# A change to a kernel

A Trainium2 kernel in Tile. Each change is traced through the code before it is run; then its result is given, and at the end why.

## The inputs

From the reference program:

~~~python
D_MODEL = 1024
BATCH = 1
SEQ = 1024
DEPTH = 1
GRID_W = 64
CTX_LEN = 256
H_A = 8
KV_A = 2
G_A = H_A // KV_A
DH_A = 64
WINDOW = 128
BLOCK = 128
BAND = BLOCK + 2 * WINDOW
H_B = 8
NOPE_B = 64
ROPE_B = 32
V_B = 64
Q_RANK = 384
KV_RANK = 256
MLA_SCALE = (NOPE_B + ROPE_B) ** -0.5
W_QA = H_A * DH_A
W_KA = KV_A * DH_A
W_VA = KV_A * DH_A
IN_WIDTHS = (W_QA, W_KA, W_VA, Q_RANK, KV_RANK, ROPE_B)
IN_DIM = sum(IN_WIDTHS)
SPLIT_POINTS = tuple(int(v) for v in np.cumsum(IN_WIDTHS)[:-1])
MIX_DIM = H_A * DH_A + H_B * V_B
N_EXPERTS = 16
CAP_FACTOR = 2
D_FF = 512
ROPE_BASE = 10000.0
EPS = 1e-6
kernel_name = "hybrid_swa_mla_ec_moe_dit"
_drawn_inputs = setup_inputs
def setup_inputs(seed: int = 0) -> dict:
    key = jax.random.key(seed)
    ks = jax.random.split(key, 20)
    f32 = jnp.float32
    L = DEPTH
    def nrm(k, shape, scale):
        return jax.random.normal(k, shape, f32) * scale
    return {
        "x": nrm(ks[0], (BATCH, SEQ, D_MODEL), 1.0),
        "c": nrm(ks[1], (BATCH, D_MODEL), 1.0),
        "ctx": nrm(ks[2], (BATCH, CTX_LEN, D_MODEL), 1.0),
        "c_ctx": nrm(ks[3], (D_MODEL,), 1.0),
        "w_mod": nrm(ks[4], (L, D_MODEL, 6 * D_MODEL), 0.5 * D_MODEL ** -0.5),
        "b_mod": nrm(ks[5], (L, 6 * D_MODEL), 0.01),
        "norm_attn": 1.0 + nrm(ks[6], (L, D_MODEL), 0.02),
        "norm_ffn": 1.0 + nrm(ks[7], (L, D_MODEL), 0.02),
        "w_in": nrm(ks[8], (L, D_MODEL, IN_DIM), D_MODEL ** -0.5),
        "sink": nrm(ks[9], (L, H_A), 0.5),
        "q_norm": 1.0 + nrm(ks[10], (L, Q_RANK), 0.02),
        "kv_norm": 1.0 + nrm(ks[11], (L, KV_RANK), 0.02),
        "w_q_up": nrm(ks[12], (L, Q_RANK, H_B * (NOPE_B + ROPE_B)), Q_RANK ** -0.5),
        "w_kv_up": nrm(ks[13], (L, KV_RANK, H_B * (NOPE_B + V_B)), KV_RANK ** -0.5),
        "w_out": nrm(ks[14], (L, MIX_DIM, D_MODEL), MIX_DIM ** -0.5),
        "w_router": nrm(ks[15], (L, D_MODEL, N_EXPERTS), D_MODEL ** -0.5),
        "w_gate": nrm(ks[16], (L, N_EXPERTS, D_MODEL, D_FF), D_MODEL ** -0.5),
        "w_up": nrm(ks[17], (L, N_EXPERTS, D_MODEL, D_FF), D_MODEL ** -0.5),
        "w_down": nrm(ks[18], (L, N_EXPERTS, D_FF, D_MODEL), D_FF ** -0.5),
        "norm_final": 1.0 + nrm(ks[19], (D_MODEL,), 0.02),
    }
def setup_inputs(seed=0):
    import zlib
    import numpy as np
    out = dict(_drawn_inputs(seed))
    spreads = {}
    factors = {'ctx': 3.433,
     'b_mod': 8.0,
     'norm_attn': 8.0,
     'norm_ffn': 8.0,
     'sink': 8.0,
     'q_norm': 8.0,
     'kv_norm': 8.0,
     'w_q_up': 3.516,
     'norm_final': 2.836}
    for name, (base, spread) in spreads.items():
        noise = np.random.default_rng([zlib.crc32(name.encode()), seed]).standard_normal(out[name].shape)
        drawn = base * np.exp(spread * noise) if base else spread * noise
        out[name] = __import__('jax').numpy.asarray(drawn.astype(out[name].dtype))
    for name, factor in factors.items():
        out[name] = (out[name] * factor).astype(out[name].dtype)
    return out
~~~

## The kernel

This version passes the check below. Parts that the changes do not touch are left out, as marked.

~~~python
from contextlib import ExitStack
import numpy as np
import concourse.bass as bass
import concourse.tile as tile
from concourse import mybir
from concourse._compat import with_exitstack
from concourse.masks import make_identity
F32 = mybir.dt.float32
F32R = mybir.dt.float32r
BF = mybir.dt.bfloat16
I32 = mybir.dt.int32
AF = mybir.ActivationFunctionType
OP = mybir.AluOpType
AX = mybir.AxisListType
PSUM = bass.MemoryType.PSUM
DRAM = bass.MemoryType.DRAM
D = 1024
S = 1024
CL = 256
NT = 8
NCT = 2
NK = NT + NCT
WIN = 1440
HA = 8
HB = 8
SC_A = 0.125
SC_B = 96 ** -0.5
NE = 16
CAP = 128
DFF = 512
EPS = 1e-6
NEG = -1e30
def f32(ap):
    return ap.bitcast(F32)
def row(src, off, n, parts):
    return bass.AP(tensor=src.tensor, offset=src.offset + off, ap=[[0, parts], [1, n]])
@with_exitstack
def tile_backbone(ctx: ExitStack, tc, x, c, ctxt, c_ctx, w_mod, b_mod, norm_attn, norm_ffn, w_in,
                  sink, q_norm, kv_norm, w_q_up, w_kv_up, w_out, w_router, w_gate, w_up, w_down,
                  norm_final, rope_a, rope_b, out):
    nc = tc.nc
    ctx.enter_context(tc.manual_schedule())
    xr = x.rearrange("b s d -> (b s) d")
    cr = ctxt.rearrange("b s d -> (b s) d")
    wmr = w_mod.rearrange("l d e -> (l d) e")
    winr = w_in.rearrange("l d e -> (l d) e")
    outr = out.rearrange("b s d -> (b s) d")
    class Pool:
        def __init__(self, name, side="left", space=None):
            kw = dict(name=name, bufs=1, side=side, reuse_waits="tile")
            if space is not None:
                kw["space"] = space
            self.g = tc.tile_pool(**kw)
            self.p = self.g.__enter__()
        def tile(self, shape, dt, name, bufs=1, tag=None):
            return self.p.tile(shape, dt, name=name, tag=tag or name, bufs=bufs)
        def close(self):
            self.g.__exit__(None, None, None)
    act = nc.scalar
    dve = nc.vector
    pool = nc.gpsimd
    pe = nc.tensor
    def copy(eng, o, i, scale=None):
        if eng is act:
            if scale is None:
                act.activation(o, i, AF.Copy)
            else:
                act.activation(o, i, AF.Copy, scale=scale)
        else:
            eng.tensor_copy(o, i)
    def split(hi_eng, lo_eng, hi, lo, src):
        copy(hi_eng, hi, src)
        lo_eng.tensor_sub(lo, src, f32(hi))
    dram = Pool("dram", space=DRAM)
    h2d = dram.tile([S, D + NE], F32, "h2d")
    accd = dram.tile([S, D], F32, "accd")
    mixd = dram.tile([D, S], F32, "mixd")
    rcd = dram.tile([HA + HB, S], F32, "rcd")
    mrd = dram.tile([2, 2 * D], F32, "mrd")
    modd = dram.tile([4, D], F32, "modd")
    con = Pool("con")
    ident = con.tile([128, 128], F32, "ident")
    make_identity(nc, ident)
    identb = con.tile([128, 128], BF, "identb")
    dve.tensor_copy(identb, ident)
    vc = con.tile([128, 21], F32, "vc")
    cs = con.tile([128, 2, 8], F32, "cs")
    vr = con.tile([21, 128], F32, "vr")
# ... lines 89 to 92 left out
    sinkb = con.tile([128, HA], F32, "sinkb")
    nc.sync.dma_start(out=sinkb, in_=row(sink, 0, HA, 128))
    sink8 = con.tile([128, HA], F32, "sink8")
    ones = con.tile([128, 128], F32, "ones")
    dve.memset(ones, 1.0)
    neghalf = con.tile([128, 1], F32, "neghalf")
    pool.memset(neghalf, -0.5)
    def rstd_of(p, ss, n):
        r = p.tile([128, 1], F32, "rstd", bufs=4)
        pool.tensor_scalar(r, ss, 1.0 / n, EPS, op0=OP.mult, op1=OP.add)
        pool.tensor_tensor(out=r, in0=r, in1=neghalf, op=OP.pow)
        return r
    p1b = Pool("p1b")
    cq = p1b.tile([128, NT, 384], F32, "cq")
    ckv = p1b.tile([128, NK, 256], F32, "ckv")
    kr = p1b.tile([128, NK, 32], F32, "kr")
    ra = p1b.tile([128, NT, 128], F32, "ra")
    rb = p1b.tile([128, NT, 64], F32, "rb")
    p1a = Pool("p1a", side="right")
    qa = p1a.tile([128, NT, 512], F32, "qa")
    ka = p1a.tile([128, NK, 128], F32, "ka")
    va = p1a.tile([128, NK, 128], F32, "va")
    mq = p1a.tile([128, 3, 128], F32, "mq")
    mlr = p1a.tile([128, 2, 128], BF, "mlr")
    ph1 = Pool("ph1")
    shb = ph1.tile([128, D], F32, "shb")
    scb = ph1.tile([128, D], F32, "scb")
    ph1b = Pool("ph1b")
    psa = Pool("psa", space=PSUM)
    def bank(tag, shape=(128, 512)):
        return psa.tile(list(shape), F32, tag, bufs={"s": 3, "x": 2, "m": 3}[tag])
    qaf = qa.rearrange("p t e -> p (t e)")
    brow, mr = qaf[0:1, 0:2 * D], qaf[0:2, 2 * D:4 * D]
    nc.sync.dma_start(out=brow, in_=row(b_mod, 0, 2 * D, 1))
    nc.sync.dma_start(out=scb, in_=row(norm_attn, 0, D, 128))
    pst = bank("m", (128, 21))
    pe.transpose(pst, vr, ident[:21, :21])
    act.activation(vc, pst, AF.Copy)
    csv = cs.rearrange("p a k -> p (a k)")
    act.activation(csv, vc[:, 0:16], AF.Exp, scale=-1.0)
    dve.tensor_scalar(csv, csv, 1.0, None, op0=OP.add)
    dve.reciprocal(csv, csv)
    dve.tensor_mul(csv, csv, vc[:, 0:16])
    psm = [bank(t, (2, 512)) for t in ("s", "s", "s", "x")]
    xts = {}
    def load_x(t):
        xt = ph1.tile([128, D], F32, "xt", bufs=2)
        src = xr[t * 128:(t + 1) * 128] if t < NT else cr[(t - NT) * 128:(t - NT + 1) * 128]
        nc.sync.dma_start(out=xt, in_=src)
        xts[t] = xt
    for n in range(4):
        pe.matmul(psm[n], ones[0:1, 0:2], brow[:, n * 512:(n + 1) * 512], start=True, stop=False)
    for k in range(8):
        wm = ph1b.tile([128, 2 * D], F32, "wm", bufs=3, tag="big")
        nc.sync.dma_start(out=wm, in_=wmr[k * 128:(k + 1) * 128, 0:2 * D])
        for n in range(4):
            pe.matmul(psm[n], cs[:, :, k], wm[:, n * 512:(n + 1) * 512], start=False, stop=(k == 7))
        if k in (3, 5):
            load_x((k - 3) // 2)
    for n in range(4):
        copy((act, dve)[n % 2], mr[:, n * 512:(n + 1) * 512], psm[n])
    for o in (D, 0):
        for n in range(2):
            pb = bank("m")
            pe.matmul(pb, ident[:2, 0:1].to_broadcast([2, 128]),
                      mr[:, o + n * 512:o + (n + 1) * 512], start=True, stop=True)
            sl = slice(n * 512, (n + 1) * 512)
            if o:
                dve.scalar_tensor_tensor(scb[:, sl], pb, 1.0, scb[:, sl], op0=OP.add, op1=OP.mult)
            else:
                act.activation(shb[:, sl], pb, AF.Copy)
    phw = Pool("phw", side="right")
    wih, wil = [], []
    for k in range(8):
        st = ph1b.tile([128, 2 * D], F32, "wst", bufs=3, tag="big")[:, :WIN]
        nc.sync.dma_start(out=st, in_=winr[k * 128:(k + 1) * 128])
        h_ = phw.tile([128, WIN], F32R, f"wih{k}")
        l_ = phw.tile([128, WIN], F32R, f"wil{k}")
        split(act, dve, h_, l_, st)
        wih.append(h_)
        wil.append(l_)
    nc.sync.dma_start(out=mrd, in_=mr)
    nc.sync.dma_start(out=ra, in_=rope_a)
    nc.sync.dma_start(out=rb, in_=rope_b)
    def late_consts():
        pool.memset(mq, 0.0)
        pool.affine_select(out=mq[:, 0], in_=mq[:, 0], pattern=[[1, 128]], compare_op=OP.is_ge, fill=NEG,
                           base=0, channel_multiplier=-1)
        pool.affine_select(out=mq[:, 2], in_=mq[:, 2], pattern=[[-1, 128]], compare_op=OP.is_ge, fill=NEG,
                           base=0, channel_multiplier=1)
        dve.tensor_copy(mlr[:, 0], mq[:, 2])
        dve.tensor_copy(mlr[:, 1], mq[:, 0])
        dve.tensor_scalar(sink8, sinkb, 1.0 / SC_A, None, op0=OP.mult)
    hT = {}
    def front(t):
        if t == NT:
            nab = ph1b.tile([128, D], F32, "h", bufs=2)
            nc.sync.dma_start(out=nab, in_=row(norm_attn, 0, D, 128))
            nc.sync.dma_start(out=scb, in_=mrd[1:2, D:].to_broadcast([128, D]))
            nc.sync.dma_start(out=shb, in_=mrd[1:2, 0:D].to_broadcast([128, D]))
            dve.scalar_tensor_tensor(scb, scb, 1.0, nab, op0=OP.add, op1=OP.mult)
        xt = xts.pop(t)
        ss = ph1b.tile([128, 1], F32, "ss", bufs=2)
        h = ph1b.tile([128, D], F32, "h", bufs=2)
        act.activation(h, xt, AF.Square, accum_out=ss)
        r = rstd_of(ph1b, ss, D)
        dve.scalar_tensor_tensor(h, xt, r, scb, op0=OP.mult, op1=OP.mult)
        pool.tensor_add(h, h, shb)
        hb = ph1b.tile([128, 2, 8, 128], F32R, "hb", bufs=3, tag="big")
        hT[t] = (h, hb[:, 0], hb[:, 1])
    def trans(t):
        h, hh, hl = hT[t]
        for b in range(2):
            pt = bank("m").rearrange("p (a b) -> p a b", a=4)
            for j in range(4):
                kk = 4 * b + j
                pe.transpose(pt[:, j], h[:, kk * 128:(kk + 1) * 128], ident)
            split(act, dve, hh[:, 4 * b:4 * b + 4], hl[:, 4 * b:4 * b + 4], pt)
    def rope(dst, src, tab, w, nh, eng):
        n = w // 4
        t1 = ph1b.tile([128, 512], F32, "rt1")[:, :nh * w]
        t2 = ph1b.tile([128, 512], F32, "rt2")[:, :nh * w]
        s3 = src
        v = lambda a: a.rearrange("p (h w) -> p h w", w=w)
        dve.tensor_mul(v(t1), s3, tab[:, None, 0:w].to_broadcast([128, nh, w]))
        v5 = lambda a: a.rearrange("p h (a c n) -> p h a c n", a=2, c=2)
        s5 = v5(s3)
        t5 = v5(v(t2))
        sn = tab[:, w:2 * w].rearrange("p (a c n) -> p a c n", a=2, c=2)
        for cc in range(2):
            dve.tensor_mul(t5[:, :, :, cc], s5[:, :, :, 1 - cc],
                           sn[:, None, :, cc].to_broadcast([128, nh, 2, n]))
        eng.tensor_add(dst, v(t1), v(t2))
    def proj(t):
        h, hh, hl = hT[t]
        lat = t < NT
        groups = [(0, 512), (512, 512), (1024, 416)] if lat else [(512, 256), (1152, 288)]
        ps = [bank(g) for g in (("s", "s", "s") if t % 2 == 0 else ("x", "x", "m"))[:len(groups)]]
        for k in range(8):
            for m, (st, mv) in enumerate(((hh, wih), (hh, wil), (hl, wih))):
                for (o, n), p in zip(groups, ps):
                    pe.matmul(p[:, :n], st[:, k], mv[k][:, o:o + n], start=(k == 0 and m == 0),
                              stop=(k == 7 and m == 2))
        return ps
    def evac(t, ps):
        lat = t < NT
        kt = t + NCT if lat else t - NT
        pk = ps[1] if lat else ps[0]
        pz = ps[2] if lat else ps[1]
        act.activation(va[:, kt], pk[:, 128:256], AF.Copy)
        junk = ph1b.tile([128, 640], F32, "junk")
        ss = ph1b.tile([128, 4], F32, "ss2", bufs=2)
        o = 128 if lat else 0
        act.activation(junk[:, 0:256], pz[:, o:o + 256], AF.Square, accum_out=ss[:, 0:1])
        rk = rstd_of(ph1b, ss[:, 0:1], 256)
        if lat:
            act.activation(junk[:, 256:512], pk[:, 256:512], AF.Square, accum_out=ss[:, 1:2])
            act.activation(junk[:, 512:640], pz[:, 0:128], AF.Square, accum_out=ss[:, 2:3])
            pool.tensor_add(ss[:, 3:4], ss[:, 1:2], ss[:, 2:3])
            rq = rstd_of(ph1b, ss[:, 3:4], 384)
            rope(qa[:, t].rearrange("p (h w) -> p h w", w=64),
                 ps[0].rearrange("p (h w) -> p h w", w=64), ra[:, t], 64, 8, pool)
            rope(ka[:, kt].rearrange("p (h w) -> p h w", w=64),
                 pk[:, 0:128].rearrange("p (h w) -> p h w", w=64), ra[:, t], 64, 2, pool)
            rope(kr[:, kt].rearrange("p (h w) -> p h w", w=32),
                 pz[:, 384:416].rearrange("p (h w) -> p h w", w=32), rb[:, t], 32, 1, dve)
            act.activation(cq[:, t, 0:256], pk[:, 256:512], AF.Copy, scale=rq)
            act.activation(cq[:, t, 256:384], pz[:, 0:128], AF.Copy, scale=rq)
        else:
            act.activation(ka[:, kt], pk[:, 0:128], AF.Copy)
            act.activation(kr[:, kt], pz[:, 256:288], AF.Copy)
        act.activation(ckv[:, kt], pz[:, o:o + 256], AF.Copy, scale=rk)
    front(0)
    trans(0)
    load_x(2)
    front(1)
    late_consts()
    for t in range(NK):
        if t + 1 < NK:
            trans(t + 1)
        ps = proj(t)
        if t + 3 < NK:
            load_x(t + 3)
        if t + 2 < NK:
            front(t + 2)
        evac(t, ps)
    phw.close()
    ph1b.close()
    ph1.close()
    wst = Pool("wst")
    wq = wst.tile([128, 3, 768], F32, "wq")
    nc.sync.dma_start(out=wq, in_=w_q_up.rearrange("l (k p) e -> p (l k) e", p=128))
    wkv = wst.tile([128, 2, 1024], F32, "wkv")
    nc.sync.dma_start(out=wkv, in_=w_kv_up.rearrange("l (k p) e -> p (l k) e", p=128))
    def finish_steps(pl, h, ou, a_row):
        st = {}
        def s0():
            l8 = pl.tile([128, 8], F32, "l8", bufs=3)
            nc.sync.dma_start(out=l8, in_=ou[64:65, :])
            st["l"] = l8
            if a_row is not None:
                n8 = pl.tile([128, 8], F32, "n8", bufs=3)
                nc.sync.dma_start(out=n8, in_=f32(a_row))
                st["n"] = n8
        def s1():
            l8 = st["l"]
            if a_row is not None:
                e8 = pl.tile([128, 8], F32, "e8", bufs=3)
                act.activation(e8, st["n"], AF.Exp, scale=SC_A, bias=sinkb[:, h:h + 1])
                dve.tensor_add(l8, l8, e8)
            dve.reciprocal(l8, l8)
            hh = h if a_row is not None else HA + h
            nc.sync.dma_start(out=rcd[hh:hh + 1].rearrange("a (p j) -> (a p) j", j=8), in_=l8)
            r = pl.tile([64, S], F32, "rbc", bufs=2)
            nc.sync.dma_start(out=r, in_=rcd[hh:hh + 1].to_broadcast([64, S]))
            st["r"] = r
        def s2():
            hh = h if a_row is not None else HA + h
            pool.tensor_mul(ou[0:64], ou[0:64], st["r"])
            nc.sync.dma_start(out=mixd[hh * 64:(hh + 1) * 64, :], in_=ou[0:64])
        return [s0, s1, s2]
    class Runner:
        def __init__(self):
            self.at = {}
            self.u = 0
        def add(self, u, f):
            self.at.setdefault(u, []).append(f)
        def run(self, units, emit_s, emit_pv, la):
            n = len(units)
            st = {}
            for u in range(n + la):
                self.u = u
                for f in self.at.pop(u, []):
                    f()
                if u < n:
                    st[u] = emit_s(u, units[u])
                if u >= la:
                    emit_pv(u - la, units[u - la], st.pop(u - la))
            for u in sorted(self.at):
                for f in self.at[u]:
                    f()
            self.at = {}
    def softmax_parts(pl, ps, n, scale):
        pf = pl.tile([128, 512], F32, "pf", bufs=2)
        ph = pl.tile([128, 512], F32R, "ph", bufs=4)
        lo = pl.tile([128, 512], F32R, "pl", bufs=4)
        act.activation(ph[:, :n], ps[:, :n], AF.Exp, scale=scale)
        act.activation(pf[:, :n], ps[:, :n], AF.Exp, scale=scale)
        return pf, ph, lo
    mac = Pool("mac")
    macc = [mac.tile([128, D], F32, f"macc{j}") for j in range(4)]
    for j in range(4):
        pool.memset(macc[j], 0.0)
        nc.sync.dma_start(out=macc[j][0:1, :], in_=row(b_mod, (2 + j) * D, D, 1))
    pend = []
    def mod_acc():
        k, j, wm = pend.pop(0)
        dve.scalar_tensor_tensor(macc[j], wm, cs[:, 0, k:k + 1], macc[j], op0=OP.mult, op1=OP.add)
    def mod_step(k, j):
        wm = mac.tile([128, D], F32, "wm2", bufs=2)
        nc.sync.dma_start(out=wm, in_=wmr[k * 128:(k + 1) * 128, (2 + j) * D:(3 + j) * D])
        pend.append((k, j, wm))
        if len(pend) > 1:
            mod_acc()
    pa = Pool("pa")
    kst, k1t = [], []
    for g in range(2):
        kst.append(pa.tile([128, NK * 128], F32R, f"ks{g}"))
        k1t.append(pa.tile([65, NK * 128], F32R, f"k1{g}"))
        dve.tensor_copy(k1t[g][64:65, :], ones[0:1, 0:1].to_broadcast([1, NK * 128]))
    vah = pa.tile([128, NK, 2, 130], F32R, "vah")
# ... lines 364 to 373 left out
        sl = slice(t0 * 128, t1 * 128)
# ... lines 375 to 381 left out
    QA = {}
    def prep_a(pair):
# ... lines 384 to 387 left out
        def alloc():
            for h in hs:
                q2[h] = pa.tile([128, S], F32R, "q2", bufs=4)
                ql[h] = pa.tile([65, S], F32R, "ql", bufs=4)
                QA[h] = (q2[h], ql[h])
                mx[h] = pa.tile([128, 8, 2], F32, "mx", bufs=4)
            nm["v"] = pa.tile([128, 16], F32, "nm", bufs=2)
# ... lines 395 to 409 left out
        def mxc(h, t):
            pm = bank("m").rearrange("p (a b) -> p a b", a=2)
            for j in range(2):
                pe.matmul(pm[:, j], q2[h][0:64, (t + j) * 128:(t + j + 1) * 128], kst[g][0:64, 0:256],
                          start=True, stop=True)
            dve.tensor_reduce(out=mx[h][:, t:t + 2, 0], in_=pm, axis=AX.X, op=OP.max)
        def mxb(h, t):
            j0, j1 = max(t - 1, 0), min(t + 2, NT)
            n = (j1 - j0) * 128
            pm = bank("m")
            pe.matmul(pm[:, :n], q2[h][0:64, t * 128:(t + 1) * 128],
                      kst[g][0:64, (NCT + j0) * 128:(NCT + j1) * 128], start=True, stop=True)
            junk = pa.tile([128, 384], F32, "mjunk")
            mo = j0 - (t - 1)
            dve.tensor_tensor_reduce(out=junk[:, :n], in0=pm[:, :n],
                                     in1=mq[:, mo:mo + (j1 - j0)].rearrange("p a b -> p (a b)"),
                                     scale=1.0, scalar=-3e38, op0=OP.add, op1=OP.max,
                                     accum_out=mx[h][:, t, 1:2])
# ... lines 428 to 431 left out
        def fin():
            for i, h in enumerate(hs):
                v = nm["v"][:, 8 * i:8 * i + 8]
                dve.tensor_max(v, mx[h][:, :, 0], mx[h][:, :, 1])
                dve.tensor_scalar(v, v, sink8[:, h:h + 1], -1.0, op0=OP.max, op1=OP.mult)
            pt = bank("m")
            pe.transpose(pt[:16, :128], nm["v"], ident)
            rr = pa.tile([16, 128], F32R, "rr", bufs=2)
            act.activation(rr, pt[:16, :128], AF.Copy)
            for i, h in enumerate(hs):
                pool.dma_start(out=ql[h][64:65, :], in_=rr[8 * i:8 * i + 8, :])
# ... lines 443 to 455 left out
    R = Runner()
# ... lines 457 to 461 left out
        base = (pr - 1) * per_pair
# ... lines 463 to 465 left out
    OU = {}
# ... lines 467 to 471 left out
        ps = bank("s")
# ... lines 473 to 485 left out
    def pv_a(u, un, pp):
# ... lines 487 to 497 left out
        if last:
            if hf == 0:
                OU[h] = pa.tile([65, S], F32, "ou", bufs=3)
# ... lines 501 to 518 left out
    qb = pbk.tile([128, NT, 768], F32, "qb")
    kn = pbk.tile([128, 4, NK * 128], F32, "kn")
    vb = pbk.tile([128, NK, 512], F32, "vb")
    ph2 = Pool("ph2")
    wqh = ph2.tile([128, 3, 768], F32R, "wqh")
    wql = ph2.tile([128, 3, 768], F32R, "wql")
    for k in range(3):
        split(act, pool, wqh[:, k], wql[:, k], wq[:, k])
    cqh = ph2.tile([128, 3, S], F32R, "cqh")
    cql = ph2.tile([128, 3, S], F32R, "cql")
# ... lines 529 to 539 left out
    for t in range(NT):
        pq = [bank("s") for _ in range(2)]
        for k in range(3):
            for m, (st, mv) in enumerate(((cqh, wqh), (cqh, wql), (cql, wqh))):
                for g in range(2):
                    pe.matmul(pq[g][:, :384], st[:, k, t * 128:(t + 1) * 128], mv[:, k, g * 384:(g + 1) * 384],
                              start=(k == 0 and m == 0), stop=(k == 2 and m == 2))
        for g in range(2):
            s3 = pq[g][:, :384].rearrange("p (h w) -> p h w", w=96)
            d3 = qb[:, t, g * 384:(g + 1) * 384].rearrange("p (h w) -> p h w", w=96)
            act.activation(d3[:, :, 0:64], s3[:, :, 0:64], AF.Copy)
            t1 = ph2.tile([128, 4, 32], F32, "t1", bufs=2)
            t2 = ph2.tile([128, 4, 32], F32, "t2", bufs=2)
            dve.tensor_mul(t1, s3[:, :, 64:96], rb[:, t, None, 0:32].to_broadcast([128, 4, 32]))
            v5 = lambda a: a.rearrange("p h (a c n) -> p h a c n", a=2, c=2)
            sn = rb[:, t, 32:64].rearrange("p (a c n) -> p a c n", a=2, c=2)
            for cc in range(2):
                dve.tensor_mul(v5(t2)[:, :, :, cc], v5(s3[:, :, 64:96])[:, :, :, 1 - cc],
                               sn[:, None, :, cc].to_broadcast([128, 4, 2, 8]))
            pool.tensor_add(d3[:, :, 64:96], t1, t2)
    ph2.close()
    pbk2 = Pool("pbk2", side="right")
    khs = [pbk2.tile([97, NK * 128], F32R, f"kh{i}") for i in range(3)]
    kls = [pbk2.tile([96, NK * 128], F32R, f"kl{i}") for i in range(3)]
    ph2 = Pool("ph2b")
    cvh = ph2.tile([128, 2, NK * 128], F32R, "cvh")
    cvl = ph2.tile([128, 2, NK * 128], F32R, "cvl")
    wkh = ph2.tile([128, 2, 512], F32R, "wkh")
    wkl = ph2.tile([128, 2, 512], F32R, "wkl")
    wvh = ph2.tile([128, 2, 512], F32R, "wvh")
    wvl = ph2.tile([128, 2, 512], F32R, "wvl")
    for k in range(2):
        w4 = wkv[:, k].rearrange("p (h a d) -> p h a d", a=2, d=64)
        v3 = lambda a: a.rearrange("p (h d) -> p h d", d=64)
        split(act, dve, v3(wkh[:, k]), v3(wkl[:, k]), w4[:, :, 0])
        split(act, dve, v3(wvh[:, k]), v3(wvl[:, k]), w4[:, :, 1])
    for t0, t1 in ((0, 4), (4, 8), (8, 10)):
        n = (t1 - t0) * 128
        sl = slice(t0 * 128, t1 * 128)
        for k in range(2):
            pt = bank("m")
            i += 1
            for t in range(t0, t1):
                pe.transpose(pt[:, (t - t0) * 128:(t - t0 + 1) * 128], ckv[:, t, k * 128:(k + 1) * 128], ident)
            act.activation(cvh[:, k, sl], pt[:, :n], AF.Copy, scale=vc[:, 19 + k:20 + k])
            dve.scalar_tensor_tensor(cvl[:, k, sl], pt[:, :n], vc[:, 19 + k:20 + k], f32(cvh[:, k, sl]),
                                     op0=OP.mult, op1=OP.subtract)
    krh = ph2.tile([32, NK * 128], F32R, "krh")
    krl = ph2.tile([32, NK * 128], F32R, "krl")
    for t0, t1 in ((0, 4), (4, 8), (8, 10)):
        n = (t1 - t0) * 128
        sl = slice(t0 * 128, t1 * 128)
        pt = bank("m")
        i += 1
        for t in range(t0, t1):
            pe.transpose(pt[:32, (t - t0) * 128:(t - t0 + 1) * 128], kr[:, t], ident)
        split(act, dve, krh[:, sl], krl[:, sl], pt[:32, :n])
    for q in range(3):
        dve.tensor_copy(khs[q][64:96, :], f32(krh))
        dve.tensor_copy(kls[q][64:96, :], f32(krl))
        dve.tensor_copy(khs[q][96:97, :], ones[0:1, 0:1].to_broadcast([1, NK * 128]))
    for pr in range(4):
        for t0, t1 in ((0, 4), (4, 8), (8, 10)):
            n = (t1 - t0) * 128
            sl = slice(t0 * 128, t1 * 128)
            pt = bank("s")
            for k in range(2):
                for m, (st, mv) in enumerate(((wkh, cvh), (wkl, cvh), (wkh, cvl))):
                    pe.matmul(pt[:, :n], st[:, k, pr * 128:(pr + 1) * 128], mv[:, k, sl],
                              start=(k == 0 and m == 0), stop=(k == 1 and m == 2))
            act.activation(kn[:, pr, sl], pt[:, :n], AF.Copy)
    for t in range(NK):
        pt = bank("s")
        for k in range(2):
            for m, (st, mv) in enumerate(((cvh, wvh), (cvh, wvl), (cvl, wvh))):
                pe.matmul(pt, st[:, k, t * 128:(t + 1) * 128], mv[:, k], start=(k == 0 and m == 0),
                          stop=(k == 1 and m == 2))
        (act.copy if t % 2 else dve.tensor_copy)(vb[:, t], pt)
    ph2.close()
    wst.close()
    p1b.close()
    pwo = Pool("pwo")
    wof = pwo.tile([128, 8, D], F32, "wof")
    pbt = Pool("pbt")
    vh = [pbt.tile([128, NK, 130], F32R, f"vh{i}") for i in range(2)]
    for i in range(2):
        dve.tensor_copy(vh[i][:, :, 64], ones[:, 0:NK])
    QB = {}
    def prep_b(h):
        st = {}
        kh, kl, vv = khs[h % 3], kls[h % 3], vh[h % 2]
        steps = []
        def kprep():
            src = kn[:, h // 2]
            if h % 2 == 0:
                act.activation(kh[0:64, :], src[0:64], AF.Copy)
                pool.tensor_sub(kl[0:64, :], src[0:64], f32(kh[0:64, :]))
            else:
                scr = pbt.tile([128, NK * 128], F32R, "scr")
                act.activation(kh[0:64, :], src[64:128], AF.Copy)
                dve.tensor_copy(scr[64:128], src[64:128])
                pool.tensor_sub(kl[0:64, :], src[64:128], f32(scr[64:128]))
        def vprep():
            src = vb[:, :, h * 64:(h + 1) * 64]
            dve.tensor_copy(vv[:, :, 0:64], src)
            pool.tensor_sub(vv[:, :, 66:130], src, f32(vv[:, :, 0:64]))
        def alloc():
            st["q"] = pbt.tile([97, S], F32R, "qh", bufs=2)
            st["l"] = pbt.tile([96, S], F32R, "ql", bufs=2)
            QB[h] = (st["q"], st["l"], kh, kl, vv)
            st["m"] = pbt.tile([128, 8, 3], F32, "mx", bufs=2)
        def tr(b):
            pt = bank("m")
            for j in range(4):
                pe.transpose(pt[:96, j * 128:(j + 1) * 128], qb[:, 4 * b + j, h * 96:(h + 1) * 96], ident)
            sl = slice(b * 512, (b + 1) * 512)
            act.activation(st["q"][0:96, sl], pt[:96], AF.Copy)
            dve.tensor_sub(st["l"][:, sl], pt[:96], f32(st["q"][0:96, sl]))
        def mxp(t, j):
            pm = bank("m")
            pe.matmul(pm, st["q"][0:96, t * 128:(t + 1) * 128], kh[0:96, j * 512:(j + 1) * 512],
                      start=True, stop=True)
            dve.tensor_reduce(out=st["m"][:, t, j:j + 1], in_=pm, axis=AX.X, op=OP.max)
        def mxq(t):
            pm = bank("m").rearrange("p (a b) -> p a b", a=2)
            for j in range(2):
                pe.matmul(pm[:, j], st["q"][0:96, (t + j) * 128:(t + j + 1) * 128], kh[0:96, 1024:1280],
                          start=True, stop=True)
            dve.tensor_reduce(out=st["m"][:, t:t + 2, 2], in_=pm, axis=AX.X, op=OP.max)
        def fin():
            nm = pbt.tile([128, 8], F32, "nm", bufs=2)
            dve.tensor_reduce(out=nm, in_=st["m"], axis=AX.X, op=OP.max)
            dve.tensor_scalar(nm, nm, -1.0, None, op0=OP.mult)
            pt = bank("m")
            pe.transpose(pt[:8, :128], nm, ident)
            rr = pbt.tile([8, 128], F32R, "rr", bufs=2)
            act.activation(rr, pt[:8, :128], AF.Copy)
            pool.dma_start(out=st["q"][96:97, :], in_=rr)
        steps += [kprep, alloc, lambda: tr(0), lambda: tr(1), vprep]
        for t in range(0, NT, 2):
            for tt in (t, t + 1):
                for j in range(2):
                    steps.append(lambda t=tt, j=j: mxp(t, j))
            steps.append(lambda t=t: mxq(t))
        steps.append(fin)
        return steps
    units = [(h, hf, kc, kc == 0, kc == NK - 1) for h in range(HB) for hf in range(2) for kc in range(NK)]
    per = 2 * NK
    for f in prep_b(0):
        f()
    for h in range(1, HB):
        steps = prep_b(h)
        for i, f in enumerate(steps):
            R.add((h - 1) * per + 2 + i * (per - 6) // len(steps), f)
    def load_wo(k):
        nc.sync.dma_start(out=wof[:, k:k + 2], in_=w_out.rearrange("l (k p) e -> p (l k) e", p=128)[:, k:k + 2])
    for k in range(0, 8, 2):
        R.add(40 + 5 * k, lambda k=k: load_wo(k))
    def s_b(u, un):
        h, hf, kc, first, last = un
        qh, ql, kh, kl, vv = QB[h]
        ps = bank("s")
        ks = slice(kc * 128, (kc + 1) * 128)
        qs = slice(hf * 512, (hf + 1) * 512)
        pe.matmul(ps, kh[:, ks], qh[:, qs], start=True, stop=False)
        pe.matmul(ps, kh[0:96, ks], ql[:, qs], start=False, stop=False)
        pe.matmul(ps, kl[:, ks], qh[0:96, qs], start=False, stop=True)
        pf, ph, lo = softmax_parts(pbt, ps, 512, SC_B)
        (dve if u % 2 else pool).tensor_sub(lo, pf, f32(ph))
        return ph, lo
    def pv_b(u, un, pp):
# ... lines 711 to 719 left out
        if last:
            if hf == 0:
                OU[h] = pbt.tile([65, S], F32, "ou", bufs=2)
# ... lines 723 to 734 left out
    gfb = mod.tile([128, D], F32, "gfb")
    aff = mod.tile([128, NT, NE], F32, "aff")
    affT = mod.tile([NE, S], F32, "affT")
    m8 = mod.tile([NE, 8], F32, "m8")
    po = Pool("po")
    wow = []
    for k in range(8):
        a = po.tile([128, D], F32R, f"woh{k}")
        b = po.tile([128, D], F32R, f"wol{k}")
        split(act, dve, a, b, wof[:, k])
        wow.append((a, b))
    gab = po.tile([128, D], F32, "gab")
    shf = po.tile([128, D], F32, "shf")
    scf = po.tile([128, D], F32, "scf")
    nfb = po.tile([128, D], F32, "h2", bufs=2)
# ... lines 750 to 753 left out
    wrf = po.tile([128, 8, NE], F32, "wrf")
    nc.sync.dma_start(out=wrf, in_=w_router.rearrange("l (k p) e -> p (l k) e", p=128))
    MX = {}
    def load_mix(g):
        m = po.tile([128, 8, 256], F32, "mix", bufs=1)
# ... lines 759 to 761 left out
        for t in (2 * g, 2 * g + 1):
            xt = po.tile([128, D], F32, "xres", bufs=2)
            nc.sync.dma_start(out=xt, in_=xr[t * 128:(t + 1) * 128])
            xs.append(xt)
        mh = po.tile([128, 8, 256], F32R, "mixh", bufs=1)
        ml = po.tile([128, 8, 256], F32R, "mixl", bufs=1)
# ... lines 768 to 771 left out
    OS = {}
    def omm(t):
        g = t // 2
        mh, ml, xs = MX[g]
        sl = slice((t % 2) * 128, (t % 2) * 128 + 128)
        pp = [pso.tile([128, 512], F32, "o", bufs=4) for _ in range(2)]
        for k in range(8):
            for m, (a, b) in enumerate(((mh, 0), (mh, 1), (ml, 0))):
                for n in range(2):
                    pe.matmul(pp[n], a[:, k, sl], wow[k][b][:, n * 512:(n + 1) * 512],
                              start=(k == 0 and m == 0), stop=(k == 7 and m == 2))
        OS[t] = pp
    def oev(t):
        g = t // 2
        xt = MX[g][2][t % 2]
        pp = OS[t]
        x1 = po.tile([128, D], F32, "x1", bufs=2)
# ... lines 789 to 793 left out
        ss = po.tile([128, 1], F32, "ss", bufs=2)
        h2 = po.tile([128, D + NE], F32, "h2", bufs=2)
# ... lines 796 to 800 left out
    def rout(t):
        h2 = OS.pop(t)
        th = po.tile([128, 8, 128], F32, "th", bufs=2)
        for b in range(2):
            pt = pso.tile([128, 512], F32, "t", bufs=2)
# ... lines 806 to 810 left out
        pr = pso.tile([128, NE], F32, "r", bufs=1)
        for k in range(8):
            pe.matmul(pr, th[:, k], wrf[:, k], start=(k == 0), stop=(k == 7))
        lg = po.tile([128, 2 * NE], F32, "lg", bufs=2)
        dve.tensor_copy(lg[:, 0:NE], pr)
        nm = po.tile([128, 2], F32, "nm", bufs=2)
# ... lines 817 to 823 left out
        pt = pso.tile([NE, 128], F32, "q", bufs=1)
# ... lines 825 to 844 left out
    pth = psx.tile([128, NE], F32, "t", bufs=2)
    pe.transpose(pth, m8[:, 7:8].to_broadcast([NE, 128]), ident[:NE, :NE])
    thr = pm.tile([128, NE], F32, "thr")
    dve.tensor_copy(thr, pth)
    ge = pm.tile([128, 2, NT, NE], BF, "ge")
# ... lines 850 to 852 left out
    onesb = pm.tile([128, 128], BF, "onesb")
    dve.memset(onesb, 1.0)
    tri = pm.tile([128, 128], BF, "tri")
    pool.affine_select(out=tri, in_=onesb, pattern=[[1, 128]], compare_op=OP.is_gt, fill=0.0, base=0,
                       channel_multiplier=-1)
    pp = psx.tile([128, 2, NT, NE], F32, "a", bufs=2)
# ... lines 859 to 862 left out
    pg = psx.tile([128, NE], F32, "t", bufs=2)
    for j in range(NT):
        pe.matmul(pg, onesb, ge[:, 0, j], start=(j == 0), stop=(j == NT - 1))
    ng = pm.tile([128, NE], F32, "ng")
    dve.tensor_copy(ng, pg)
    BIG = 4096.0
    pos = pm.tile([128, 2, NT, NE], F32, "pos")
# ... lines 870 to 874 left out
    slot = pm.tile([128, CAP], F32, "slot")
    pool.iota(slot, pattern=[[1, CAP]], base=0, channel_multiplier=0, allow_small_or_imprecise_dtypes=True)
    tv = pm.tile([128, NT, 2], BF, "tv")
    pool.iota(tv[:, :, 0], pattern=[[0, NT]], base=0, channel_multiplier=1, allow_small_or_imprecise_dtypes=True)
    pool.iota(tv[:, :, 1], pattern=[[128, NT]], base=0, channel_multiplier=0, allow_small_or_imprecise_dtypes=True)
    nfin = pm.tile([128, D], F32, "nfin")
    nc.sync.dma_start(out=nfin, in_=row(norm_final, 0, D, 128))
    XG, IDX, XT = {}, {}, {}
    def pick(e):
        oh = pm.tile([128, NT, CAP], BF, "oh", bufs=2)
        dve.tensor_tensor(out=oh, in0=slot[:, None, :].to_broadcast([128, NT, CAP]),
                          in1=pos[:, 0, :, e:e + 1].to_broadcast([128, NT, CAP]), op=OP.is_equal)
        pi = psx.tile([128, 2], F32, "t", bufs=2)
        for t in range(NT):
            pe.matmul(pi, oh[:, t], tv[:, t], start=(t == 0), stop=(t == NT - 1))
        i2 = pm.tile([128, 2], F32, "i2", bufs=2)
        dve.tensor_copy(i2, pi)
        ix = pm.tile([128, 1], I32, "ix", bufs=4)
        dve.tensor_add(ix, i2[:, 0:1], i2[:, 1:2])
        IDX[e] = ix
        xg = pm.tile([128, D + NE], F32, "xg", bufs=3)
# ... lines 896 to 898 left out
    def tx(e):
        xg = XG[e]
        th = pm.tile([128, 8, 128], F32R, "xh", bufs=2)
        tl = pm.tile([128, 8, 128], F32R, "xl", bufs=2)
        for b in range(2):
            pt = psx.tile([128, 512], F32, "t", bufs=2)
            for j in range(4):
                kk = 4 * b + j
                pe.transpose(pt[:, j * 128:(j + 1) * 128], xg[:, kk * 128:(kk + 1) * 128], ident)
            pv = pt.rearrange("p (a b) -> p a b", a=4)
            split(act, dve, th[:, 4 * b:4 * b + 4], tl[:, 4 * b:4 * b + 4], pv)
        XT[e] = (th, tl)
# ... lines 911 to 920 left out
    def w_load(i):
# ... lines 922 to 924 left out
        st = wms.tile([128, 2, 1024], F32, "wst", bufs=4)
# ... lines 926 to 934 left out
    def w_split(i):
        if i >= len(seq):
            return
        src = staged.pop(i)
        hi = wmoe.tile([128, 2, 512], F32R, "wh", bufs=10)
        lo = wmoe.tile([128, 2, 512], F32R, "wl", bufs=10)
        act.activation(hi, src, AF.Copy)
        (pool if i % 3 == 2 else dve).tensor_sub(lo, src, f32(hi))
        W[i] = (hi, lo)
    GU, HT, acc = {}, {}, {}
    def gu_step(i, e, k):
        th, tl = XT[e]
        if k == 0:
            acc[e] = (psx.tile([128, 512], F32, "a", bufs=2), psx.tile([128, 512], F32, "u", bufs=2))
# ... lines 949 to 953 left out
        if k == 7:
            XT.pop(e)
            pa_, pu_ = acc.pop(e)
            sg = pm.tile([128, DFF], F32, "sg", bufs=1)
            act.activation(sg, pa_, AF.Silu)
            hh = pm.tile([128, DFF], F32, "hmid", bufs=2)
            dve.tensor_mul(hh, sg, pu_)
            GU[e] = hh
    def h_trans(e):
        hh = GU.pop(e)
        pt = psx.tile([128, 512], F32, "t", bufs=2)
        for j in range(4):
            pe.transpose(pt[:, j * 128:(j + 1) * 128], hh[:, j * 128:(j + 1) * 128], ident)
        th = pm.tile([128, 4, 128], F32R, "hth", bufs=2)
        tl = pm.tile([128, 4, 128], F32R, "htl", bufs=2)
        split(act, dve, th, tl, pt.rearrange("p (a b) -> p a b", a=4))
        HT[e] = (th, tl)
    def d_step(i, e, k):
        th, tl = HT[e]
        if k == 0:
            acc[e] = [psx.tile([128, 512], F32, f"y{n}") for n in range(2)]
        py = acc[e]
# ... lines 976 to 979 left out
        if k == 3:
            HT.pop(e)
            acc.pop(e)
            yt = pm.tile([128, D], F32, "yt", bufs=2)
# ... lines 984 to 990 left out
    LD, LS = 8, 6
# ... lines 992 to 1015 left out
    for t in range(NT):
        a = pmf.tile([128, D], F32, "fin", bufs=8)
        nc.sync.dma_start(out=a, in_=accd[t * 128:(t + 1) * 128])
        ss = pmf.tile([128, 1], F32, "fss", bufs=4)
        junk = pmf.tile([128, D], F32, "fjunk", bufs=2)
        act.activation(junk, a, AF.Square, accum_out=ss)
# ... lines 1022 to 1031 left out
def _rope_tables(half, nf):
    pos_all = np.arange(S)
    inv = (np.float32(10000.0) ** (-np.arange(nf, dtype=np.float32) / np.float32(nf))).astype(np.float32)
    cols, sins = [], []
    for pos in (pos_all // 64, pos_all % 64):
        ang = pos.astype(np.float32)[:, None] * inv[None, :]
        cos, sin = np.cos(ang).astype(np.float32), np.sin(ang).astype(np.float32)
        cols += [cos, cos]
        sins += [-sin, sin]
    t = np.concatenate(cols + sins, axis=1)
    return np.ascontiguousarray(t.reshape(NT, 128, -1).transpose(1, 0, 2))
_INS = ["x", "c", "ctx", "c_ctx", "w_mod", "b_mod", "norm_attn", "norm_ffn", "w_in", "sink", "q_norm",
        "kv_norm", "w_q_up", "w_kv_up", "w_out", "w_router", "w_gate", "w_up", "w_down", "norm_final"]
def kernel(**inputs):
# ... lines 1046 to 1049 left out
    def add(name, a):
        a = np.ascontiguousarray(a)
        arrays[f"in_{name}_dram"] = a
        args.append(nc.dram_tensor(f"in_{name}_dram", a.shape, mybir.dt.from_np(a.dtype),
                                   kind="ExternalInput").ap())
# ... lines 1055 to 1058 left out
    args.append(nc.dram_tensor("out_0_dram", (1, S, D), F32, kind="ExternalOutput").ap())
# ... lines 1060 to 1064 left out
~~~

## The check

Each version is built for the chip and then run in the instruction-level simulator with its race detector on. The run must end, and the outputs must be finite and agree with the reference within bounds. A version can fail by a data race, a semaphore race, a deadlock, NaN or inf, wrong values, a read of memory that it has not written, or a refusal by the build. The simulator fills memory that was never written with NaN and refuses most reads of bytes that still belong to an earlier tile. Tile gives a tile its slot at its first write; tiles of one tag take their slots in the order in which the code first writes them, while other ready work may be reordered; a deadlock over slots is found when the kernel is built.

## Change 1, to the kernel above

~~~diff
--- before.py
+++ after.py
@@ -76,7 +76,7 @@
     accd = dram.tile([S, D], F32, "accd")
     mixd = dram.tile([D, S], F32, "mixd")
     rcd = dram.tile([HA + HB, S], F32, "rcd")
-    mrd = dram.tile([2, 2 * D], F32, "mrd")
+    mrd = dram.tile([1, 2 * D], F32, "mrd")
     modd = dram.tile([4, D], F32, "modd")
     con = Pool("con")
     ident = con.tile([128, 128], F32, "ident")
@@ -103,11 +103,12 @@
         pool.tensor_tensor(out=r, in0=r, in1=neghalf, op=OP.pow)
         return r
     p1b = Pool("p1b")
-    cq = p1b.tile([128, NT, 384], F32, "cq")
     ckv = p1b.tile([128, NK, 256], F32, "ckv")
     kr = p1b.tile([128, NK, 32], F32, "kr")
-    ra = p1b.tile([128, NT, 128], F32, "ra")
     rb = p1b.tile([128, NT, 64], F32, "rb")
+    p1c = Pool("p1c")
+    cq = p1c.tile([128, NT, 384], F32, "cq")
+    ra = p1c.tile([128, NT, 128], F32, "ra")
     p1a = Pool("p1a", side="right")
     qa = p1a.tile([128, NT, 512], F32, "qa")
     ka = p1a.tile([128, NK, 128], F32, "ka")
@@ -118,13 +119,13 @@
     shb = ph1.tile([128, D], F32, "shb")
     scb = ph1.tile([128, D], F32, "scb")
     ph1b = Pool("ph1b")
+    wmp = Pool("wmp", side="right")
     psa = Pool("psa", space=PSUM)
     def bank(tag, shape=(128, 512)):
         return psa.tile(list(shape), F32, tag, bufs={"s": 3, "x": 2, "m": 3}[tag])
     qaf = qa.rearrange("p t e -> p (t e)")
-    brow, mr = qaf[0:1, 0:2 * D], qaf[0:2, 2 * D:4 * D]
+    brow, mr = qaf[0:1, 0:2 * D], qaf[0:4, 2 * D:4 * D]
     nc.sync.dma_start(out=brow, in_=row(b_mod, 0, 2 * D, 1))
-    nc.sync.dma_start(out=scb, in_=row(norm_attn, 0, D, 128))
     pst = bank("m", (128, 21))
     pe.transpose(pst, vr, ident[:21, :21])
     act.activation(vc, pst, AF.Copy)
@@ -133,7 +134,16 @@
     dve.tensor_scalar(csv, csv, 1.0, None, op0=OP.add)
     dve.reciprocal(csv, csv)
     dve.tensor_mul(csv, csv, vc[:, 0:16])
-    psm = [bank(t, (2, 512)) for t in ("s", "s", "s", "x")]
+    c4 = con.tile([128, 2, 16], F32R, "c4")
+    dve.tensor_copy(c4[:, 0], csv)
+    dve.tensor_sub(c4[:, 1], csv, f32(c4[:, 0]))
+    c4v = c4.rearrange("p s (a k) -> p (s a) k", a=2)
+    bsel = con.tile([1, 4], F32, "bsel")
+    dve.memset(bsel, 0.0)
+    dve.memset(bsel[:, 0:2], 1.0)
+    sel = con.tile([4, 2], F32, "sel")
+    dve.tensor_add(sel, ident[:4, 0:2], ident[:4, 2:4])
+    psm = [bank(t, (4, 512)) for t in ("s", "s", "s", "x")]
     xts = {}
     def load_x(t):
         xt = ph1.tile([128, D], F32, "xt", bufs=2)
@@ -141,55 +151,43 @@
         nc.sync.dma_start(out=xt, in_=src)
         xts[t] = xt
     for n in range(4):
-        pe.matmul(psm[n], ones[0:1, 0:2], brow[:, n * 512:(n + 1) * 512], start=True, stop=False)
+        pe.matmul(psm[n], bsel, brow[:, n * 512:(n + 1) * 512], start=True, stop=False)
     for k in range(8):
         wm = ph1b.tile([128, 2 * D], F32, "wm", bufs=3, tag="big")
         nc.sync.dma_start(out=wm, in_=wmr[k * 128:(k + 1) * 128, 0:2 * D])
-        for n in range(4):
-            pe.matmul(psm[n], cs[:, :, k], wm[:, n * 512:(n + 1) * 512], start=False, stop=(k == 7))
+        wmh = wmp.tile([128, 2 * D], F32R, "wmh", bufs=2)
+        wml = wmp.tile([128, 2 * D], F32R, "wml", bufs=2)
+        for q in range(2):
+            sl = slice(q * D, (q + 1) * D)
+            split(act, dve, wmh[:, sl], wml[:, sl], wm[:, sl])
+            for w_ in (wmh, wml):
+                for n in (2 * q, 2 * q + 1):
+                    pe.matmul(psm[n], c4v[:, :, k], w_[:, n * 512:(n + 1) * 512], start=False,
+                              stop=(k == 7 and w_ is wml))
         if k in (3, 5):
             load_x((k - 3) // 2)
-    for n in range(4):
+    nc.sync.dma_start(out=scb, in_=row(norm_attn, 0, D, 128))
+    for n in (2, 3, 0, 1):
         copy((act, dve)[n % 2], mr[:, n * 512:(n + 1) * 512], psm[n])
     for o in (D, 0):
         for n in range(2):
             pb = bank("m")
-            pe.matmul(pb, ident[:2, 0:1].to_broadcast([2, 128]),
+            pe.matmul(pb, sel[:, 0:1].to_broadcast([4, 128]),
                       mr[:, o + n * 512:o + (n + 1) * 512], start=True, stop=True)
             sl = slice(n * 512, (n + 1) * 512)
             if o:
                 dve.scalar_tensor_tensor(scb[:, sl], pb, 1.0, scb[:, sl], op0=OP.add, op1=OP.mult)
             else:
                 act.activation(shb[:, sl], pb, AF.Copy)
+    wmp.close()
     phw = Pool("phw", side="right")
-    wih, wil = [], []
-    for k in range(8):
-        st = ph1b.tile([128, 2 * D], F32, "wst", bufs=3, tag="big")[:, :WIN]
-        nc.sync.dma_start(out=st, in_=winr[k * 128:(k + 1) * 128])
-        h_ = phw.tile([128, WIN], F32R, f"wih{k}")
-        l_ = phw.tile([128, WIN], F32R, f"wil{k}")
-        split(act, dve, h_, l_, st)
-        wih.append(h_)
-        wil.append(l_)
-    nc.sync.dma_start(out=mrd, in_=mr)
-    nc.sync.dma_start(out=ra, in_=rope_a)
-    nc.sync.dma_start(out=rb, in_=rope_b)
-    def late_consts():
-        pool.memset(mq, 0.0)
-        pool.affine_select(out=mq[:, 0], in_=mq[:, 0], pattern=[[1, 128]], compare_op=OP.is_ge, fill=NEG,
-                           base=0, channel_multiplier=-1)
-        pool.affine_select(out=mq[:, 2], in_=mq[:, 2], pattern=[[-1, 128]], compare_op=OP.is_ge, fill=NEG,
-                           base=0, channel_multiplier=1)
-        dve.tensor_copy(mlr[:, 0], mq[:, 2])
-        dve.tensor_copy(mlr[:, 1], mq[:, 0])
-        dve.tensor_scalar(sink8, sinkb, 1.0 / SC_A, None, op0=OP.mult)
     hT = {}
-    def front(t):
+    def front(t, fast=False):
         if t == NT:
             nab = ph1b.tile([128, D], F32, "h", bufs=2)
             nc.sync.dma_start(out=nab, in_=row(norm_attn, 0, D, 128))
-            nc.sync.dma_start(out=scb, in_=mrd[1:2, D:].to_broadcast([128, D]))
-            nc.sync.dma_start(out=shb, in_=mrd[1:2, 0:D].to_broadcast([128, D]))
+            nc.sync.dma_start(out=scb, in_=mrd[0:1, D:].to_broadcast([128, D]))
+            nc.sync.dma_start(out=shb, in_=mrd[0:1, 0:D].to_broadcast([128, D]))
             dve.scalar_tensor_tensor(scb, scb, 1.0, nab, op0=OP.add, op1=OP.mult)
         xt = xts.pop(t)
         ss = ph1b.tile([128, 1], F32, "ss", bufs=2)
@@ -197,7 +195,7 @@
         act.activation(h, xt, AF.Square, accum_out=ss)
         r = rstd_of(ph1b, ss, D)
         dve.scalar_tensor_tensor(h, xt, r, scb, op0=OP.mult, op1=OP.mult)
-        pool.tensor_add(h, h, shb)
+        (dve if fast else pool).tensor_add(h, h, shb)
         hb = ph1b.tile([128, 2, 8, 128], F32R, "hb", bufs=3, tag="big")
         hT[t] = (h, hb[:, 0], hb[:, 1])
     def trans(t):
@@ -223,17 +221,22 @@
             dve.tensor_mul(t5[:, :, :, cc], s5[:, :, :, 1 - cc],
                            sn[:, None, :, cc].to_broadcast([128, nh, 2, n]))
         eng.tensor_add(dst, v(t1), v(t2))
-    def proj(t):
-        h, hh, hl = hT[t]
-        lat = t < NT
-        groups = [(0, 512), (512, 512), (1024, 416)] if lat else [(512, 256), (1152, 288)]
-        ps = [bank(g) for g in (("s", "s", "s") if t % 2 == 0 else ("x", "x", "m"))[:len(groups)]]
+    def proj(ts, hook=None):
+        pss = []
+        for t in ts:
+            lat = t < NT
+            groups = [(0, 512), (512, 512), (1024, 416)] if lat else [(512, 256), (1152, 288)]
+            pss.append((groups, [bank(g) for g in (("s", "s", "s") if t % 2 == 0 else ("x", "x", "m"))[:len(groups)]]))
         for k in range(8):
-            for m, (st, mv) in enumerate(((hh, wih), (hh, wil), (hl, wih))):
-                for (o, n), p in zip(groups, ps):
-                    pe.matmul(p[:, :n], st[:, k], mv[k][:, o:o + n], start=(k == 0 and m == 0),
-                              stop=(k == 7 and m == 2))
-        return ps
+            if hook is not None:
+                hook(k)
+            for t, (groups, ps) in zip(ts, pss):
+                h, hh, hl = hT[t]
+                for m, (st, mv) in enumerate(((hh, wih), (hh, wil), (hl, wih))):
+                    for (o, n), p in zip(groups, ps):
+                        pe.matmul(p[:, :n], st[:, k], mv[k][:, o:o + n], start=(k == 0 and m == 0),
+                                  stop=(k == 7 and m == 2))
+        return [ps for _, ps in pss]
     def evac(t, ps):
         lat = t < NT
         kt = t + NCT if lat else t - NT
@@ -262,18 +265,61 @@
             act.activation(ka[:, kt], pk[:, 0:128], AF.Copy)
             act.activation(kr[:, kt], pz[:, 256:288], AF.Copy)
         act.activation(ckv[:, kt], pz[:, o:o + 256], AF.Copy, scale=rk)
-    front(0)
+    wih, wil = [], []
+    wst_ = {}
+    def win_load(k):
+        wst_[k] = ph1b.tile([128, 2 * D], F32, "wst", bufs=3, tag="big")[:, :WIN]
+        nc.sync.dma_start(out=wst_[k], in_=winr[k * 128:(k + 1) * 128])
+    def win_split(k):
+        h_ = phw.tile([128, WIN], F32R, f"wih{k}")
+        l_ = phw.tile([128, WIN], F32R, f"wil{k}")
+        split(act, dve if k % 2 else pool, h_, l_, wst_.pop(k))
+        wih.append(h_)
+        wil.append(l_)
+    def late_consts():
+        pool.memset(mq, 0.0)
+        pool.affine_select(out=mq[:, 0], in_=mq[:, 0], pattern=[[1, 128]], compare_op=OP.is_ge, fill=NEG,
+                           base=0, channel_multiplier=-1)
+        pool.affine_select(out=mq[:, 2], in_=mq[:, 2], pattern=[[-1, 128]], compare_op=OP.is_ge, fill=NEG,
+                           base=0, channel_multiplier=1)
+        dve.tensor_copy(mlr[:, 0], mq[:, 2])
+        dve.tensor_copy(mlr[:, 1], mq[:, 0])
+        dve.tensor_scalar(sink8, sinkb, 1.0 / SC_A, None, op0=OP.mult)
+    front(0, True)
+    win_load(0)
     trans(0)
-    load_x(2)
-    front(1)
+    front(1, True)
+    win_load(1)
+    trans(1)
+    def hook(k):
+        if k + 2 < 8:
+            win_load(k + 2)
+        win_split(k)
+        if k == 7:
+            nc.sync.dma_start(out=ra, in_=rope_a)
+            nc.sync.dma_start(out=rb, in_=rope_b)
+            load_x(2)
+            load_x(3)
+    ps01 = proj((0, 1), hook)
+    for o in (0, D):
+        for n in range(2):
+            pb = bank("m", (1, 512))
+            pe.matmul(pb, sel[:, 1:2], mr[:, o + n * 512:o + (n + 1) * 512], start=True, stop=True)
+            act.activation(mr[0:1, o + n * 512:o + (n + 1) * 512], pb, AF.Copy)
+    nc.sync.dma_start(out=mrd, in_=mr[0:1, :])
+    front(2)
+    trans(2)
+    evac(0, ps01[0])
+    front(3)
     late_consts()
-    for t in range(NK):
+    for t in range(2, NK):
+        ps = proj((t,))[0]
+        if t == 2:
+            evac(1, ps01[1])
         if t + 1 < NK:
             trans(t + 1)
-        ps = proj(t)
-        if t + 3 < NK:
-            load_x(t + 3)
         if t + 2 < NK:
+            load_x(t + 2)
             front(t + 2)
         evac(t, ps)
     phw.close()
@@ -617,6 +663,7 @@
         (act.copy if t % 2 else dve.tensor_copy)(vb[:, t], pt)
     ph2.close()
     wst.close()
+    p1c.close()
     p1b.close()
     pwo = Pool("pwo")
     wof = pwo.tile([128, 8, D], F32, "wof")
~~~

### Trace

1. The hunks, in diff order.
 - `mrd` shrinks to one row.
 - `cq` and `ra` move to a new left pool `p1c`, which is closed between `wst` and `p1b`.
 - A right pool `wmp` is opened over `p1a` and closed before `phw`. `mr` grows to four partitions.
 - The `norm_attn` load moves after the modulation loop.
 - `c4`, `bsel` and `sel` join `con`. `psm` gets four rows, and the modulation matmuls become F32R hi/lo products.
 - The context modulation is folded into `mr[0:1]` after the first projection.
 - The `w_in` load and split move into `hook(k)`, called inside `proj((0, 1), hook)`. Loads 0 and 1 come earlier.
 - `trans(1)` now precedes the loop, and the loop starts at t = 2.

2. Is the modulation algebra right? `c4v` merges `(s a)`, so its rows are hi latent, hi context, lo latent, lo context. `bsel` is [1,1,0,0], so bias enters rows 0 and 1 only. `sel` column 0 is e0+e2 and column 1 is e1+e3. Each row group meets both `wmh` and `wml`, which gives all four partial products. The sums are the two modulation vectors, so the values hold.

3. Is the accumulation legal? For each bank, the `bsel` matmul has `start=True`, with K=1, M=4, N=512. It clears the bank's bits and sets its columns, and the later matmuls add (the Trainium skill's PSUM page). Stop falls on k=7 with `wml`, the last write. The four groups use s, s, s, x, one bank each. The F32 bias matmul and the F32R matmuls both accumulate in fp32, and each pairs equal operand dtypes. No fault appears here.

4. Are the new operands written first? `c4[:, 0]` and `c4[:, 1]` are written by VectorE from `csv` after its final multiply. `bsel` is fully cleared before its first two columns are set. `sel` adds two slices of `ident`, which was made at the start. `mr` has all four partitions written by the copies from `(4, 512)` banks before `sel` reads them. `scb` is loaded before the `scalar_tensor_tensor` that reads it.

5. Does the in-place fold destroy something? Each matmul reads `mr[:, slice]`, then ScalarE writes `mr[0:1, slice]` from `pb`. The slices are disjoint across trips. The latent vector was already broadcast into `scb` and `shb`. The `mrd` DMA copies row 0, and `front(8)` reads `mrd[0:1]`. `mr` occupies `qa` tiles 4 to 7, first overwritten by `evac(4)`, and Tile orders that against the DMA by tile access. This closes.

6. Space in bytes, with padding to 32:
 - printed `con` tiles: 2048 + 192 = 2240
 - `p1b` plus `p1c`: 12288+10240+1280+4096+2048 = 29952
 - `ph1`: 16384
 - `ph1b`: 24576+8192+64+128+2048+2048+2560+64 = 39680
 - `p1a`: 28672
 - `phw`: 16·1440·4 = 92160

 The sum is 209088 against about 208 KiB. Lines 89 to 92 are unseen, but the growth is only 192 bytes. During modulation, `wmp` needs 32768 in place of the 92160 of `phw`. Space suffices.

7. PSUM around the joint projection: t=0 takes s, s, s and t=1 takes x, x, m. That leaves two m banks for the four `pb` tiles and `trans(2)`, each evacuated at once. `proj((2,))` wants the three s banks, and `evac(0, ps01[0])` comes before it. `proj((3,))` wants x, x, m, and `evac(1, ...)` comes at t=2. At t=9 the context groups take x, x, and those were evacuated at t=7. No cycle.

8. `xt` has two slots. Loads 0 and 1 come at k=3 and 5, and loads 2 and 3 at `hook(7)`, after `front(0)` and `front(1)`. In the loop, `load_x(4)` at t=2 follows `front(2)`, and `load_x(9)` at t=7 follows `front(7)`. The h tag at t=6 takes `nab` after `trans(6)` and h8 after `trans(7)`. Both suffice.

9. The tag "big" has `bufs=3`, shared by `wm`, `wst` and `hb`. Could more than three be live? After wm7 the first writes come in this order:
 - `win_load(0)` writes wst0
 - `trans(0)` writes hb0
 - `win_load(1)` writes wst1
 - `trans(1)` writes hb1

 The `hb` tile() call in `front` does not count, because the slot comes with the first write. wm5, wm6 and wm7 free their slots after their splits, so wst0, hb0 and wst1 fill all three.

10. What can free a slot for hb1? hb0 is read by `pe.matmul(... st[:, k] ...)` up to k=7 of the joint projection. wst1 is read by `win_split(1)`. wst0 is read by `split(act, dve if k % 2 else pool, h_, l_, wst_.pop(k))` in `hook(0)`. All three readers are written after `trans(1)`. The earliest is the split of wst0, which begins with a ScalarE copy.

11. hb1's first write, in `trans(1)`, is also a ScalarE copy: `split(act, dve, hh[...], hl[...], pt)`. With `act` in code order, that copy waits for wst0's release, and the release waits for a later copy on the same queue. The Trainium skill states that the ScalarE queue is strict FIFO, so the chip cannot let the second copy pass. That is a cycle in code order.

12. Could the builder move the split of wst0 ahead? Its inputs are ready: wst0 is loaded and `wih0` has its own slot. Had it moved, hb1 would take wst0's slot and each later `wst` would pass through the one remaining slot, so the sequence would finish. Against this, the kernel enters `tc.manual_schedule()`, whose name indicates that the written order is kept. No printed line settles it.

13. The hook also runs `win_load(k + 2)` before `win_split(k)`. That supposes three staged `wst` tiles beside hb0 and hb1, so five live tiles against three slots. In the old code every `wst` was split directly after its load and no `hb` was yet live, so three slots were enough. The change keeps the count and overlaps the two uses.

14. Weighing: arithmetic, initialisation, space and banks close. The remaining fault is the slot cycle of steps 9 to 11, certain under written order and avoided if the copy for `wih0` is moved ahead of `trans(1)`. The forecast is a deadlock over the tag "big", found at build, with a pass remaining possible through reordering.

Verdict before the run: it deadlocks (chance of passing: 35 in 100).

### Result

The version deadlocked.

~~~text
DeadlockException: Deadlock detected!
Tile hb_332 (needed by I-340, InstActivation from kernel.py::66) is waiting for a slot of tag 'big' of pool 'ph1b' (bufs=3); all of that tag's slots are held by hb_307, wst_308, wst_333.
If the tiles on a line above must be live at the same time, raise bufs= for their tag or give some of them another tag.
  line 1107, in kernel: with tile.TileContext(nc) as tc:
~~~

## Trying a fix

Steps 9 to 11 found it. Waiting `hb_332` is the `hb` of `front(1)`, first written by a copy in `trans(1)`; `hb_307` is that of `front(0)`. `wst_308` and `wst_333` are `win_load(0)` and `win_load(1)`. Step 13's staging must leave the three "big" slots.

~~~diff
--- before.py
+++ after.py
@@ -268,6 +268,8 @@
     wih, wil = [], []
     wst_ = {}
+    cqf = cq.rearrange("p t e -> p (t e)")
+    stage = (cqf[:, 0:WIN], cqf[:, WIN:2 * WIN], ckv.rearrange("p t e -> p (t e)")[:, 0:WIN])
     def win_load(k):
-        wst_[k] = ph1b.tile([128, 2 * D], F32, "wst", bufs=3, tag="big")[:, :WIN]
+        wst_[k] = stage[k % 3]
         nc.sync.dma_start(out=wst_[k], in_=winr[k * 128:(k + 1) * 128])
     def win_split(k):
~~~

The `w_in` rows stage in `cq` (2880 of 3072 elements) and `ckv` (1440 of 2560), idle until `evac(0)`, so no space is added. Load k+3 follows split k, preserving three stages. Tag "big" now serves `wm`, then `hb`, whose third slot is free for `trans(2)`. Risks are dependency tracking over the flattened views and faults the build deadlock hid, such as the strided F32R operand `c4v`. These look smaller than the fault removed. Chance of passing: 82 in 100.

The patched version passed the check.

The run confirms that staging in `cq` and `ckv` cures the slot cycle; the patched version was not run on a chip. It gives up no part of the change, and staging three deep remains. "Must leave the three 'big' slots" is too strong: `hb0` and `hb1` hold two, so one stage could pass through the third if each split came before the next load. No other printed place needs mending.

## Why change 1 failed

The message names the waiting tile and the three holders. By the rule given under the check, a tile needs a free slot of its tag at its first write, and a slot whose release needs work written behind that write on the same queue cannot supply it in the kept order. Before the change, the same three slots were enough because each `wst` was split right after its load, all before `front(0)`, so no `hb` stood beside an unsplit staging tile.

On a chip. The build stops while the instructions are being ordered, so no program exists and nothing reaches a chip.

The trace in hindsight. The forecast was right, and steps 9 to 11 decided it. Steps 6 and 13 recount correctly: 209088 bytes, and five live tiles against three slots. Step 12 left open whether the split of wst0 could move ahead; the result shows that it was not moved. The build stopped before the algebra, accumulation and bank findings of steps 2 to 8 could be tested. The patched version passed with those lines unchanged, which agrees with them and with the space of step 6, the unseen lines 89 to 92 included.

To carry over. When a change moves loads or splits across the first writes of other tiles sharing their tag, list the tag's first writes in code order. Where the written order is kept, check that the release of each needed slot needs neither the write that waits for it nor work written behind that write on the same queue. Where ready work may be reordered, a release written later can still supply the slot, provided that nothing it needs waits for that write.
